# A change to a kernel

A Trainium2 kernel in raw Bass. Each change is traced through the code before it is run; then its result is given, and at the end why.

## The inputs

From the reference program:

~~~python
D_MODEL = 1024
BATCH = 1
SEQ = 512
DEPTH = 2
GRID_W = 64
CTX_LEN = 256
BLK = 128
ROPE_BASE = 10000.0
NORM_EPS = 1e-6
A_HEADS = 8
A_KV_HEADS = 2
A_HD = 64
A_WINDOW = 128
B_HEADS = 4
B_HD = 128
B_CHUNK = 128
B_FORGET_BIAS = 3.0
C_HEADS = 4
C_Q_LORA = 512
C_KV_LORA = 256
C_NOPE = 128
C_ROPE = 64
C_VD = 128
D_HEADS = 4
D_HD = 64
D_VD = 2 * D_HD
N_BRANCH = 4
BRANCH_W = 512
FFN_HIDDEN = ((8 * D_MODEL + 3 * 256 - 1) // (3 * 256)) * 256
IN_SPLITS = (A_HEADS * A_HD, A_KV_HEADS * A_HD, A_KV_HEADS * A_HD,
             B_HEADS * B_HD, B_HEADS * B_HD, B_HEADS * B_HD, 4 * B_HEADS, B_HEADS * B_HD,
             C_Q_LORA, C_KV_LORA, C_ROPE,
             D_HEADS * 2 * D_HD, D_HEADS * 2 * D_HD, D_HEADS * D_VD,
             N_BRANCH * D_MODEL)
IN_OFFSETS = tuple(int(o) for o in np.cumsum(IN_SPLITS)[:-1])
D_IN = sum(IN_SPLITS)
kernel_name = 'hybrid_gated_parallel_mixer_dit'
_drawn_inputs = setup_inputs
def setup_inputs(seed: int = 0) -> dict:
    key = jax.random.key(seed)
    ks = iter(jax.random.split(key, 32))
    f32 = jnp.float32
    def nrm(shape, scale):
        return jax.random.normal(next(ks), shape, f32) * scale
    def gain(shape):
        return 1.0 + nrm(shape, 0.05)
    L = DEPTH
    forget_offset = jnp.repeat(jnp.array([0.0, B_FORGET_BIAS, 0.0, B_FORGET_BIAS], f32), B_HEADS)
    return {
        'x': nrm((BATCH, SEQ, D_MODEL), 1.0),
        'c': nrm((BATCH, D_MODEL), 1.0),
        'ctx': nrm((BATCH, CTX_LEN, D_MODEL), 1.0),
        'c_ctx': nrm((D_MODEL,), 1.0),
        'w_mod': nrm((L, D_MODEL, 6 * D_MODEL), 0.5 * D_MODEL ** -0.5),
        'b_mod': nrm((L, 6 * D_MODEL), 0.01),
        'g_mix_pre': gain((L, D_MODEL)),
        'g_mix_post': gain((L, D_MODEL)),
        'g_ffn_pre': gain((L, D_MODEL)),
        'g_ffn_post': gain((L, D_MODEL)),
        'w_in': nrm((L, D_MODEL, D_IN), D_MODEL ** -0.5),
        'a_sink': nrm((L, A_HEADS), 1.0),
        'b_gate_bias': nrm((L, 4 * B_HEADS), 0.1) + forget_offset,
        'c_g_q': gain((L, C_Q_LORA)),
        'c_g_kv': gain((L, C_KV_LORA)),
        'c_w_uq': nrm((L, C_Q_LORA, C_HEADS * (C_NOPE + C_ROPE)), C_Q_LORA ** -0.5),
        'c_w_uk': nrm((L, C_KV_LORA, C_HEADS * C_NOPE), C_KV_LORA ** -0.5),
        'c_w_uv': nrm((L, C_KV_LORA, C_HEADS * C_VD), C_KV_LORA ** -0.5),
        'd_lam_q1': nrm((L, D_HD), 0.1),
        'd_lam_k1': nrm((L, D_HD), 0.1),
        'd_lam_q2': nrm((L, D_HD), 0.1),
        'd_lam_k2': nrm((L, D_HD), 0.1),
        'd_g_sub': gain((L, D_VD)),
        'w_branch': nrm((L, N_BRANCH, BRANCH_W, D_MODEL), BRANCH_W ** -0.5),
        'w_out': nrm((L, D_MODEL, D_MODEL), D_MODEL ** -0.5),
        'w_gate_up': nrm((L, D_MODEL, 2 * FFN_HIDDEN), D_MODEL ** -0.5),
        'w_down': nrm((L, FFN_HIDDEN, D_MODEL), FFN_HIDDEN ** -0.5),
    }
def setup_inputs(seed=0):
    import zlib
    import numpy as np
    out = dict(_drawn_inputs(seed))
    spreads = {}
    factors = {'a_sink': 200.0,
     'c_g_q': 8.0,
     'c_g_kv': 8.0,
     'd_lam_q1': 5.803,
     'd_lam_k1': 200.0,
     'd_lam_q2': 30.207,
     'd_g_sub': 16.793}
    for name, (base, spread) in spreads.items():
        noise = np.random.default_rng([zlib.crc32(name.encode()), seed]).standard_normal(out[name].shape)
        drawn = base * np.exp(spread * noise) if base else spread * noise
        out[name] = jnp.asarray(drawn.astype(out[name].dtype))
    for name, factor in factors.items():
        out[name] = (out[name] * factor).astype(out[name].dtype)
    return out
~~~

## The kernel

This version passes the check below. Parts that the changes do not touch are left out, as marked.

~~~python
from contextlib import ExitStack
from itertools import chain
import numpy as np
import concourse.bass as bass
from concourse import mybir
ALU = mybir.AluOpType
ACT = mybir.ActivationFunctionType
AX = mybir.AxisListType.X
F32 = mybir.dt.float32
F32R = mybir.dt.float32r
BF16 = mybir.dt.bfloat16
P = 128
D_MODEL, SEQ, CTX_LEN, DEPTH, GRID_W, ROPE_BASE = 1024, 512, 256, 2, 64, 10000.0
TOK = CTX_LEN + SEQ
NT = TOK // P
CT = CTX_LEN // P
KD = D_MODEL // P
# ... lines 18 to 20 left out
HD = 128
C_NOPE, C_ROPE = 128, 64
# ... lines 23 to 25 left out
BW = 512
# ... lines 27 to 39 left out
UNIT = 2048
WT = TOK
# ... lines 42 to 45 left out
    def __init__(self, layer, name, n, nt, kc, lat, x, kind, dst=None):
        self.layer, self.name, self.n, self.nt, self.kc, self.lat = layer, name, n, nt, kc, lat
        self.x, self.kind, self.dst = x, kind, dst
        self.last = self.early = False
        self.halves = 1 if lat else 2
def groups_of(phase):
    kind, _, arg = phase
# ... lines 53 to 59 stand in the diff
    def behind(self, at):
        return [i for i in range(self.per * at, self.per * (at + 1)) if i < self.end - self.first]
    def rest(self, weight_units):
        return range(min(self.per * weight_units, self.end - self.first), self.end - self.first)
def plan():
    phases = [("setup", 0, None), ("load_x", 0, None), ("mod", 0, None)]
# ... lines 66 to 103 left out
    unit = tile = hid = merged = 0
    last = None
# ... lines 106 to 113 left out
    last.last = True
    for before, (kind, _, groups) in zip(phases, phases[1:]):
        if before[0] in ("norm_mix", "norm_ffn", "split_merged"):
# ... lines 117 to 119 left out
    for at, name, l, first, end, tile in ((0, "misc", 0, 8, 15, 4), (0, "d_q", 0, 15, 21, 20), (0, "w_out", 0, 21, 24, 24),
                                          (0, "up0", 1, 0, 11, 0), (1, "misc", 1, 11, 18, 4), (1, "d_q", 1, 18, 24, 20)):
# ... lines 122 to 126 left out
    first = whole if g.name in SQUARED else 1 if peel or g.early else 0
    end = whole - (1 if g.last and g.n % 2 == 0 else 0)
# ... lines 129 to 136 left out
        end = 0
# ... lines 138 to 149 left out
    return sum(fill_quota(l, kind, j) for j in range(i + 1)) // (3 * KD)
# ... lines 151 to 166 left out
def build(nc, x, c, ctx_in, c_ctx, w_mod, b_mod, g_mix_pre, g_mix_post, g_ffn_pre, g_ffn_post, w_in, a_sink,
          b_gate_bias, c_g_q, c_g_kv, c_w_uq, c_w_uk, c_w_uv, d_lam_q1, d_lam_k1, d_lam_q2, d_lam_k2, d_g_sub,
          w_branch, w_out, w_gate_up, w_down, rope_cos, rope_sin, out):
    phases, n_units, background = plan()
    stack = ExitStack()
    with stack:
        def sb(name, shape, dt=F32):
            return stack.enter_context(nc.sbuf_tensor(name, shape, dt))
        def sem(name):
            return stack.enter_context(nc.semaphore(name))
        ident, ones = sb("ident", [P, P]), sb("ones", [P, P])
# ... lines 178 to 182 left out
        silu_c = sb("silu_c", [P, KD, 2])
# ... lines 184 to 189 left out
        lam_s = sb("lam_s", [P, DEPTH, 2])
# ... lines 191 to 194 left out
        mean, root = sb("mean", [P, NT]), sb("root", [P, NT])
# ... lines 196 to 207 left out
        u_base = nc.sbuf_base - 2 * KD * WT * 4
        w_raw = [sb(f"w_raw{i}", [P, UNIT]) for i in range(2)]
        w_hi = [sb(f"w_hi{i}", [P, UNIT], F32R) for i in range(2)]
        w_lo = [sb(f"w_lo{i}", [P, UNIT], F32R) for i in range(2)]
        NX = 33
        space = sb("space", [P, NX, WT])
# ... lines 214 to 225 left out
        mod_ring = [words(0, 3 * UNIT)[:, i * UNIT:(i + 1) * UNIT] for i in range(3)] + \
            [words(16, 5 * UNIT)[:, i * UNIT:(i + 1) * UNIT] for i in range(5)]
        first_part = nc.alloc_sbuf_tensor_at("first_part", [P, 8, 2, 256], F32, offset=u_base)
        def back_raw(bk, slot):
            return words(bk.tile, 2 * UNIT)[:, slot * UNIT:(slot + 1) * UNIT]
        def back_part(bk, slot):
# ... lines 232 to 237 stand in the diff
        c_st = words(29, 2 * HEADS * (HD + 1)).rearrange("p (d h n) -> p d h n", d=2, h=HEADS)
        B_TWO = words(8, 6 * BW).rearrange("p (r s h n) -> p r s h n", r=3, s=2, h=HEADS)
# ... lines 240 to 253 left out
        ps = stack.enter_context(nc.psum_tensor("ps", [P, 8, 512], F32))
# ... lines 255 to 259 left out
        vectors_in, scalars_in, bcast_in = sem("vectors_in"), sem("scalars_in"), sem("bcast_in")
        mod_landed = [sem(f"mod_landed{i}") for i in range(8)]
# ... lines 262 to 267 stand in the diff
        acc_free = [sem("acc_free0"), sem("acc_free1")]
        gate_silu, hid_ready, hid_hi_done, hid_split = (sem("gate_silu"), sem("hid_ready"), sem("hid_hi_done"),
# ... lines 270 to 273 left out
        square_done, square_used, sums_ready = sem("square_done"), sem("square_used"), sem("sums_ready")
        mean_ready, root_ready, diag_ready, rstd_ready = (sem("mean_ready"), sem("root_ready"), sem("diag_ready"),
                                                          sem("rstd_ready"))
        scaled, shifted, split_hi, split_lo = sem("scaled"), sem("shifted"), sem("split_hi"), sem("split_lo")
        h_loaded, h_stored, x_loaded = sem("h_loaded"), sem("h_stored"), [sem(f"x_loaded{t}") for t in range(NT)]
# ... lines 279 to 298 left out
        lf_abs, lf_log, lf_ready, cum_ready = sem("lf_abs"), sem("lf_log"), sem("lf_ready"), sem("cum_ready")
# ... lines 300 to 302 left out
            def did(self, ins):
                ins.then_inc(self.sem, 1)
                self.n += 1
            def wait(self):
                self.eng.wait_ge(self.sem, self.n)
        class Phases:
            def __init__(self, eng):
                self.eng, self.n = eng, 0
            def end(self):
# ... lines 312 to 320 left out
        def toks(lat):
            return LAT if lat else ALL
# ... lines 323 to 344 left out
        def norm_spec(kind, l):
            q = l == DEPTH - 1
            if kind == "norm_mix":
                return [(list(range(8, 16)), KD, False, lambda k, s: gain[:, l, 0, k, s:s + 1],
                         lambda k, s: mod_t[:, l, k, s:s + 1], (u_hi, u_lo), FFN_SCR)]
            if kind == "norm_ffn":
                return [(list(range(0, 8)), KD, q, lambda k, s: gain[:, l, 2, k, s:s + 1],
                         lambda k, s: mod_t[:, l, 24 + k, s:s + 1], (u_hi, u_lo), (16, 17, 18, 19, 20))]
            if kind == "norm_c":
                return [([12, 13], 2, False, lambda k, s: vec[:, l, ROWS["c_g_kv"] + k:ROWS["c_g_kv"] + k + 1],
                         None, (ckv_hi, ckv_lo), (14, 15, 24, 25, 26)),
                        (list(range(8, 12)), 4, q, lambda k, s: vec[:, l, ROWS["c_g_q"] + k:ROWS["c_g_q"] + k + 1],
                         None, (cq_hi, cq_lo), (14, 15, 24, 25, 26))]
            if kind == "post_mix":
                return [(list(range(8, 16)), KD, q, lambda k, s: gain[:, l, 1, k, s:s + 1], None, 0, (16, 17, 18, 19, 20))]
            return [(list(range(0, 8)), KD, q, lambda k, s: gain[:, l, 3, k, s:s + 1], None, 8, FFN_SCR)]
        def squared_before(kind, l):
            return kind != "norm_c"
# ... lines 363 to 443 left out
        def _(sp):
# ... lines 445 to 455 left out
            def load_unit(g, it, s):
# ... lines 457 to 490 left out
                elif name.startswith("uq"):
                    width, first = (C_NOPE, 0) if name == "uq_nope" else (C_ROPE, C_NOPE)
# ... lines 493 to 511 left out
                elif name == "w_out":
                    quarters(r8, w_out[l].rearrange("(k p) n -> p k n", p=P)[:, :, cols(0, 256, 256)])
                else:
                    first = COL["gates"] + D_MODEL * int(name[5]) if name.startswith("gates") else COL[name]
                    first += PARKED1 * P if name == "gates1_rest" else 0
                    quarters(r8, win[:, :, cols(first, 256, 256)])
            groups_in_order = [g for phase in phases for g in groups_of(phase)]
            load_unit(groups_in_order[0], 0, 0)
            tokens = [ctx_in[0, t * P:(t + 1) * P, :] for t in range(CT)] + \
                     [x[0, t * P:(t + 1) * P, :] for t in range(SEQ // P)]
# ... lines 522 to 528 stand in the diff
            rest = []
            def flush():
                while rest:
                    load_back(*rest.pop(0))
            for index, phase in enumerate(phases):
                groups = groups_of(phase)
                bk = background.get(index)
                for g in groups:
                    def unit(it, s):
                        if g is not groups_in_order[0]:
                            load_unit(g, it, s)
                        if bk is not None and isinstance(it, int) and g.u0 - groups[0].u0 + s + 2 * it == 1:
                            sp.wait_ge(others_end, 3 * index)
                            sp.wait_ge(pe_end, index)
# ... lines 543 to 553 left out
                if bk is not None:
                    rest += [(bk, 0, i) for i in bk.rest(sum(g.n for g in groups))]
            sp.wait_ge(out_stored, 16 * (SEQ // P))
# ... lines 557 to 571 stand in the diff
                pe.wait_ge(back_summed, bk.b0 + i + 1 + 2 * bk.per * it)
                for j in range(2):
                    last = part_product(back_part(bk, (bk.b0 + i) % 2), j, 4 * (bk.first + i) + 8 * bk.per * it)
# ... lines 575 to 586 left out
            def early_unit(g):
                pe.wait_ge(w_lo_done, g.u0 + 1)
# ... lines 589 to 596 left out
            def gemm_unit(g, it, s, bk, at):
                slot = (g.u0 + s) % 2
                early = g.early and isinstance(it, int) and 2 * it + s == 0
                if not early:
                    pe.wait_ge(w_lo_done, g.u0 + s + 2 * it + 1)
# ... lines 602 to 613 left out
            def gemm(groups, bk):
                for g in groups:
# ... lines 616 to 619 left out
                        n.ysp += 1
                    pairs(pe, g, lambda it, s: gemm_unit(g, it, s, bk, g.u0 - groups[0].u0), peel=bk is not None)
# ... lines 622 to 643 stand in the diff
                        pe.wait_ge(tr_copied, n.tr - 1)
                    for i, tile in enumerate(src):
# ... lines 646 to 649 left out
            def fill_products(g, fill_bank):
                x_hi, x_lo = X[g.x]
                for v in range(g.n):
                    slot = (g.u0 + v) % 2
                    wv = [w[:, 0:g.kc * g.nt * P].rearrange("p (k n) -> p k n", k=g.kc)
                          for w in (w_hi[slot], w_lo[slot])]
                    pe.wait_ge(w_lo_done, g.u0 + v + 1)
                    for j in range(g.nt):
                        for half in range(g.halves):
# ... lines 659 to 661 left out
                            cols = fill_cols(g, half)
# ... lines 663 to 856 left out
            for index, (kind, l, arg) in enumerate(phases):
                if kind == "gemm":
                    gemm(arg, background.get(index))
                elif kind == "mod":
                    pe.wait_ge(vectors_in, 16 * 10 * DEPTH)
                    for ll in range(DEPTH):
                        nc.tensor.transpose(ps[:, ll, 0:N_ROWS], vec_rows[0:N_ROWS, ll, :],
# ... lines 864 to 878 stand in the diff
                        for half in range(2):
                            i = n.tr
                            if i >= 2:
                                pe.wait_ge(tr_copied, i - 1)
                            for b in range(4):
                                k = 4 * half + b
                                last = nc.tensor.transpose(ps[:, 4 + i % 2, b * P:(b + 1) * P],
                                                           x_tok[:, t, k * P:(k + 1) * P], ident[:, :])
# ... lines 887 to 894 stand in the diff
                        n.hi += sum(spec[1] for spec in norm_spec(kind, l))
                elif kind == "split_merged":
                    early_unit(phases[index + 1][2][0])
                elif kind.startswith("prep_"):
                    if kind != "prep_b":
                        transposes(v_blocks(kind, l))
                    else:
# ... lines 902 to 909 left out
                        nc.tensor.transpose(ps[0:48, 2, 0:P], r_in[:, :].rearrange("p d t h -> p (d t h)"),
                                            ident[:, :]).then_inc(r_turned, 1)
# ... lines 912 to 940 left out
        def _(act):
            ph, n, own = Phases(act), Counts(), Order(act, act_step)
            A = nc.scalar.activation
            def split(g, it, s):
                slot, u = (g.u0 + s + 1) % 2, g.u0 + s + 2 * it + 1
                if isinstance(u, int) and u >= n_units:
                    return
                act.wait_ge(w_landed[slot], 64 * ((g.u0 + s + 1) // 2 + 1) + 64 * it)
                if not (isinstance(u, int) and u < 2):
                    act.wait_ge(acc_ready, g.t0 + g.nt * s + 2 * g.nt * it)
                A(w_hi[slot][:, :], w_raw[slot][:, :], ACT.Copy).then_inc(w_hi_done, 1)
# ... lines 952 to 1025 left out
            def squares(kind, l, spec, following):
                src, chunks, lat, _, shift, dst, scr = spec
                tok = toks(lat)
                if not squared_before(kind, l):
                    for k in range(chunks):
                        square(k, scr, lat, chunk_at(src[k], lat), chunk_at)
                n.sq += chunks - 1
                n.mean += 1
                if kind.startswith("post"):
                    if squares_next(kind, l):
                        for k in range(chunks):
                            act.wait_ge(split_lo, n.low + k + 1)
                            square(k, scr, lat, chunk_at(dst + k, lat), chunk_at)
                    n.low += chunks
                if kind.startswith("post"):
                    n.chunk += chunks
                    return
                if kind != "norm_c":
                    split(following, 0, 0)
                hi, _ = dst
                for k in range(chunks):
                    i = n.chunk
                    act.wait_ge(scaled, i + 1)
                    tmp = space[:, scr[3 + k % 2], :]
                    if shift is None:
                        A(hi[:, k, tok], tmp[:, tok], ACT.Copy).then_inc(split_hi, 1)
                    else:
                        for sg, seg in segments(lat):
                            last = A(hi[:, k, seg], tmp[:, seg], ACT.Identity, bias=shift(k, sg))
                        last.then_inc(split_hi, 1)
                    n.chunk += 1
# ... lines 1057 to 1152 left out
            def mlstm(l, groups):
# ... lines 1154 to 1176 left out
                def exps(k):
# ... lines 1178 to 1186 left out
                    A(b_ex[:, i % 2], b_arg[:, i % 2], ACT.Exp).then_inc(m_ex, 1)
# ... lines 1188 to 1199 left out
                for k, (_, _, want, _) in enumerate(steps):
# ... lines 1201 to 1203 left out
                    if want:
                        act.wait_ge(m_wt, n.lstm_w + 1)
                        A(b_wts, ps[:, 3, :].rearrange("p (h n) -> p h n", h=HEADS), ACT.Copy).then_inc(m_wts, 1)
# ... lines 1207 to 1214 left out
                for tile in range(HEADS):
                    act.wait_ge(acc_free[0], (t0 + 1 + HEADS * halves) // 2)
                    act.wait_ge(acc_free[1], (t0 + HEADS * halves) // 2)
# ... lines 1218 to 1222 left out
            for index, (kind, l, arg) in enumerate(phases):
                if kind == "gemm":
                    gemm(l, arg)
                elif kind == "setup":
                    load_vectors(act, 0)
                    act.wait_ge(w_landed[0], 64)
                    A(w_hi[0][:, :], w_raw[0][:, :], ACT.Copy).then_inc(w_hi_done, 1)
                elif kind == "mod":
                    act.wait_ge(tr_ready, n.tr + DEPTH)
                    for ll in range(DEPTH):
                        A(vec[:, ll, :], ps[:, ll, 0:N_ROWS], ACT.Copy).then_inc(tr_copied, 1)
                    n.tr += DEPTH
                    act.wait_ge(tr_copied, n.tr)
                    own.did(A(silu_c[:, :, 0], vec[:, 0, ROWS["c_ctx"]:ROWS["c_ctx"] + KD], ACT.Silu))
                    own.did(A(silu_c[:, :, 1], vec[:, 0, ROWS["c"]:ROWS["c"] + KD], ACT.Silu))
                    own.wait()
# ... lines 1239 to 1249 stand in the diff
                        act.dma_start(gbias[:, ll, :], b_gate_bias[ll:ll + 1, :].partition_broadcast(P)).then_inc(bcast_in, 16)
                        for i, src in enumerate((d_lam_q1, d_lam_k1, d_lam_q2, d_lam_k2)):
                            act.dma_start(lam_in[:, ll, i, :], src[ll:ll + 1, :].partition_broadcast(P)).then_inc(bcast_in, 16)
                    n.tr += 2 * NT
                elif kind in ("norm_mix", "norm_ffn", "norm_c", "post_mix", "post_ffn"):
# ... lines 1255 to 1257 left out
                    if kind in ("norm_mix", "norm_ffn"):
                        first = 8 if kind == "norm_mix" else 0
                        act.dma_start(h_dram[:, :, :], space[:, first:first + 8, :]).then_inc(h_stored, 16)
# ... lines 1261 to 1265 left out
                elif kind.startswith("prep_"):
                    blocks = v_blocks(kind, l)
                    for i, (srcs, t) in enumerate(blocks):
                        act.wait_ge(tr_ready, n.tr + 1)
                        bank = ps[:, 4 + n.tr % 2, :]
                        if kind == "prep_b" and len(srcs) == 4:
                            A(vaug[:, t, :, 0:HD], bank.rearrange("p (h n) -> p h n", h=HEADS),
                              ACT.Copy).then_inc(tr_copied, 1)
                        elif kind == "prep_b":
                            A(gates[:, t, :], bank[:, 0:16], ACT.Copy).then_inc(tr_copied, 1)
                        elif kind == "prep_a":
                            A(av_tok[:, t, :], bank[:, 0:P], ACT.Copy).then_inc(tr_copied, 1)
                        else:
                            A(v_tok[:, t, :], bank, ACT.Copy).then_inc(tr_copied, 1)
                        n.tr += 1
                    if kind == "prep_b":
                        act.wait_ge(lf_abs, DEPTH + l + 1)
                        own.did(A(ls[:, :, :, :], ls[:, :, :, :], ACT.Exp, scale=-1.0))
                        own.wait()
                        A(ls[:, :, :, :], ls[:, :, :, :], ACT.Ln, bias=1.0).then_inc(lf_log, 1)
# ... lines 1286 to 1291 left out
                elif kind == "gate_b":
                    n.tr += NT - (CT if l == DEPTH - 1 else 0)
                    tok = toks(l == DEPTH - 1)
                    for slot in range(2):
                        act.wait_ge(g_stored[slot], 16 * ((n.staged + 1 - slot) // 2))
# ... lines 1297 to 1311 left out
        def _(dve):
            ph, n, own = Phases(dve), Counts(), Order(dve, dve_step)
            V = nc.vector
            def split(g, it, s):
                slot, u = (g.u0 + s + 1) % 2, g.u0 + s + 2 * it + 1
                if isinstance(u, int) and u >= n_units:
                    return
                dve.wait_ge(w_hi_done, u + 1)
                V.tensor_tensor(w_lo[slot][:, :], w_raw[slot][:, :], w_hi[slot][:, :].bitcast(F32),
                                ALU.subtract).then_inc(w_lo_done, 1)
            def gemm_unit(g, it, s, bk, at):
# ... lines 1323 to 1328 left out
                for j in range(g.nt):
                    t = g.t0 + g.nt * s + j
                    if g.kind == "swiglu" and j == 1:
# ... lines 1332 to 1337 left out
                        dve.sem_inc(acc_free[t % 2], 1)
                    elif g.kind == "add":
                        dve.wait_ge(acc_ready, t + 1 + g.nt * 2 * it)
                        dst = tile_at(dst_tile(g, it, s, j), g.lat)
                        V.tensor_tensor(dst, dst, acc(t % 2, g.lat), ALU.add).then_inc(acc_free[t % 2], 1)
                    elif g.kind == "merge":
                        i, _ = g.dst
                        tile = g.nt * (2 * it + s) + j
                        dve.wait_ge(acc_ready, t + 1)
                        if i == 1:
                            dve.wait_ge(acc_free[0], (g.t0 + 1) // 2)
                            dve.wait_ge(acc_free[1], g.t0 // 2)
# ... lines 1350 to 1358 left out
                        dve.sem_inc(acc_free[t % 2], 1)
            def scalars():
                dve.wait_ge(bcast_in, 16 * 6 * DEPTH)
                own.did(V.tensor_scalar(nsink[:, :, :], sink[:, :, :], -1.0, None, ALU.mult))
                for ll in range(DEPTH):
                    own.did(V.tensor_tensor(lam_in[:, ll, 0:4:2, :], lam_in[:, ll, 0:4:2, :],
                                            lam_in[:, ll, 1:4:2, :], ALU.mult))
                    own.wait()
                    V.reduce_sum(lam_s[:, ll, :], lam_in[:, ll, 0:4:2, :], AX).then_inc(lf_abs, 1)
            def chunk_sums(part, raw, unit):
                for k in range(KD):
                    if k:
                        dve.wait_ge(sum_step, 2 * KD * unit + 2 * k)
                    for sg in range(2):
                        w = raw[:, k * 256:(k + 1) * 256]
                        if k == 0:
                            ins = V.tensor_scalar(part[:, sg], w, silu_c[:, 0, sg:sg + 1], None, ALU.mult)
                        else:
                            ins = V.scalar_tensor_tensor(part[:, sg], w, silu_c[:, k, sg:sg + 1], part[:, sg],
                                                         ALU.mult, ALU.add)
                        ins.then_inc(sum_step, 1)
                dve.wait_ge(sum_step, 2 * KD * unit + 2 * KD)
            def back_sums(bk, it, i):
                q = bk.b0 + i + 2 * bk.per * it
                slot = (bk.b0 + i) % 2
# ... lines 1384 to 1394 stand in the diff
                                                ("g_ffn_post", 5))):
                    if not first < (m + 1) * KD <= end:
                        continue
                    md = mod_t[:, ll, m * KD:(m + 1) * KD, :]
                    if m in (1, 4):
                        own.did(V.tensor_scalar(gain[:, ll, gi], md, 1.0, None, ALU.add))
                        own.wait()
                        md = gain[:, ll, gi]
                    gv = vec[:, ll, ROWS[name]:ROWS[name] + KD].unsqueeze(2).to_broadcast([P, KD, 2])
                    own.did(V.tensor_tensor(gain[:, ll, gi], md, gv, ALU.mult))
                own.wait()
            def add_square(k, scr, lat):
                if k == 0:
                    return
                dve.wait_ge(square_done, n.sq + n.mean + k + 1)
                if k > 1:
# ... lines 1411 to 1433 stand in the diff
                    (1, slice(TOK // 2, TOK), ps[:, 7, 0:TOK // 2])]
# ... lines 1435 to 1717 left out
                n.lstm += len(steps)
            n.lstm_m = 0
# ... lines 1720 to 1726 stand in the diff
                if kind == "gemm":
                    bk = background.get(index)
                    for g in arg:
                        def unit(it, s):
# ... lines 1731 to 1735 left out
                            if isinstance(it, int):
                                ropes(arg, g.u0 - arg[0].u0 + 2 * it + s)
                        pairs(dve, g, unit, peel=bk is not None)
                    for i in bk.rest(sum(g.n for g in arg)) if bk is not None else ():
                        back_sums(bk, 0, i)
                elif kind == "setup":
                    dve.wait_ge(w_hi_done, 1)
                    V.tensor_tensor(w_lo[0][:, :], w_raw[0][:, :], w_hi[0][:, :].bitcast(F32),
                                    ALU.subtract).then_inc(w_lo_done, 1)
                elif kind == "mod":
                    n.tr += DEPTH
# ... lines 1747 to 1757 stand in the diff
                        own.did(V.tensor_tensor(neg_lam[:, ll:ll + 1], lam_s[:, ll, 1:2], lam_s[:, ll, 0:1],
                                                ALU.subtract))
# ... lines 1760 to 1764 left out
                elif kind == "load_x":
                    for t in range(NT):
                        for half in range(2):
                            dve.wait_ge(tr_ready, n.tr + 1)
                            V.tensor_copy(space[:, 8 + 4 * half:12 + 4 * half, t * P:(t + 1) * P],
                                          ps[:, 4 + n.tr % 2, :].rearrange("p (k n) -> p k n", k=4)).then_inc(
                                              tr_copied, 1)
# ... lines 1772 to 1778 stand in the diff
                        dve.wait_ge(tr_copied, n.tr)
                        own.did(V.tensor_tensor(gates[:, :, :], gates[:, :, :],
                                                gbias[:, l, :].unsqueeze(1).to_broadcast([P, NT, 16]), ALU.add))
# ... lines 1782 to 1785 left out
                        dve.sem_inc(lf_abs, 1)
# ... lines 1787 to 1791 left out
                        dve.sem_inc(lf_ready, 1)
# ... lines 1793 to 1799 left out
                        dve.sem_inc(r_ready, 1)
# ... lines 1801 to 1820 left out
                elif kind == "split_merged":
                    tok = toks(l == DEPTH - 1)
# ... lines 1823 to 1837 left out
        def _(pool):
            ph, n, own = Phases(pool), Counts(), Order(pool, pool_step)
            G = nc.gpsimd
            def gemm(groups):
                if groups[-1].name == "branch1":
                    tok = toks(groups[0].lat)
                    for h in range(HEADS):
                        n.ysp += 1
                        pool.wait_ge(y_hi_done, n.ysp)
                        G.tensor_tensor(y_lo[:, h, tok], space[:, 16 + h, tok], y_hi[:, h, tok].bitcast(F32),
                                        ALU.subtract).then_inc(y_split, 1)
                kind = ROPES_OF.get(groups[0].name)
                if kind is not None:
                    cos, _, _, t2 = rope_space(kind)
                    n.ropes_in += 32
                    pool.wait_ge(rope_in, n.ropes_in)
                    first = n.rope
# ... lines 1855 to 1863 left out
                for g in groups:
                    if g.kind == "merge" and g.dst[0] != 1:
                        tok = toks(g.lat)
# ... lines 1867 to 1872 left out
                    if g.kind == "swiglu":
                        def body(it, s):
                            hid = g.h0 + s + 2 * it
                            k = s + 2 * it
                            tok = toks(g.lat)
# ... lines 1878 to 1880 left out
                            G.tensor_copy(hid_hi[:, kk, tok], src).then_inc(hid_hi_done, 1)
                            pool.wait_ge(hid_hi_done, hid + 1)
# ... lines 1883 to 1895 stand in the diff
                for k in range(chunks if kind.startswith("post") else 0):
                    pool.wait_ge(scaled, n.chunk + k + 1)
                    G.tensor_tensor(space[:, dst + k, tok], space[:, dst + k, tok], space[:, scr[3 + k % 2], tok],
                                    ALU.add).then_inc(split_lo, 1)
                n.chunk += chunks
            def mlstm(l):
# ... lines 1902 to 1904 left out
                for k, (d, ch, want, first) in enumerate(steps):
                    if want:
# ... lines 1907 to 1913 left out
                            own.wait()
                            G.tensor_tensor(h_out, h_out, b_num[:, :, 0:HD], ALU.add).then_inc(m_h, 1)
# ... lines 1916 to 1922 stand in the diff
                    own.did(G.memset(mask[:, :, :], 0.0))
# ... lines 1924 to 1932 left out
                                                base=0, pattern=[[-sign, P]], channel_multiplier=sign))
                    own.wait()
# ... lines 1935 to 1945 stand in the diff
                    for _ in range(len(attend_jobs(l, arg[0])) // HEADS):
# ... lines 1947 to 1978 left out
~~~

## The check

Each version is built for the chip and then run in the instruction-level simulator with its race detector on. The run must end, and the outputs must be finite and agree with the reference within bounds. A version can fail by a data race, a semaphore race, a deadlock, NaN or inf, wrong values, a read of memory that it has not written, or a refusal by the build. The simulator fills memory that was never written with NaN and refuses most reads of bytes that still belong to an earlier tile.

## Change 1, to the kernel above

~~~diff
--- before.py
+++ after.py
@@ -53,7 +53,8 @@
     return arg if kind in ("gemm", "mlstm") else [arg[1]] if kind == "attend" else []
 PARKED1 = 6
 SQUARED = ("w_out", "down1")
-PE_MOD = 4
+MOD_DVE = (2, 4)
+MOD_PE = (0, 1, 3, 5, 6, 7)
 class Background:
     def __init__(self, layer, first, end, per, b0, tile):
         self.layer, self.first, self.end, self.per, self.b0, self.tile = layer, first, end, per, b0, tile
@@ -232,6 +233,7 @@
             return words(bk.tile, 2 * UNIT + 1024)[:, 2 * UNIT + slot * 512:2 * UNIT + slot * 512 + 512].rearrange(
                 "p (s n) -> p s n", s=2)
         vec_rows = space[:, 29, WT - DEPTH * P:WT].rearrange("p (l n) -> p l n", l=DEPTH)
+        mod_rows = nc.alloc_sbuf_tensor_at("mod_rows", [P, 2048], F32, offset=u_base + 4096 * 4)
         x_tok = nc.alloc_sbuf_tensor_at("x_tok", [P, NT, D_MODEL], F32, offset=u_base + KD * WT * 4)
         vaug = words(20, NT * HEADS * (HD + 1)).rearrange("p (t h n) -> p t h n", t=NT, h=HEADS)
         hacc = words(4, NT * BW).rearrange("p (t n) -> p t n", t=NT)
@@ -262,6 +264,7 @@
         back_landed = [sem(f"back_landed{i}") for i in range(2)]
         back_summed, back_used, first_summed = sem("back_summed"), sem("back_used"), sem("first_summed")
         sum_step = sem("sum_step")
+        row_ready, row_copied = sem("row_ready"), sem("row_copied")
         w_landed = [sem(f"w_landed{i}") for i in range(2)]
         w_hi_done, w_lo_done = sem("w_hi_done"), sem("w_lo_done")
         acc_ready = sem("acc_ready")
@@ -522,7 +525,6 @@
             for t in range(NT):
                 sp.dma_start(x_tok[:, t, :], tokens[t]).then_inc(x_loaded[t], 16)
             load_vectors(sp, 1)
-            sp.wait_ge(vectors_in, 16 * 10 * DEPTH)
             for i in range(8):
                 sp.dma_start(mod_ring[i].rearrange("p (k n) -> p k n", k=KD), mod_cols(0, i * 256)).then_inc(
                     mod_landed[i], 16)
@@ -557,15 +559,22 @@
         @block.tensor
         def _(pe):
             ph, n = Phases(pe), Counts()
-            def mod_product(unit, j, cols):
+            def mod_product(at, i):
                 for k in range(KD):
-                    last = nc.tensor.matmul(ps[:, 7, cols], unit[:, k * 256 + j * P:k * 256 + (j + 1) * P],
-                                            silu_c[:, k, :], start=k == 0, stop=k == KD - 1)
-                return last
-            def part_product(part, j, at):
+                    last = nc.tensor.matmul(ps[0:2, at % 4, 0:256], silu_c[:, k, :],
+                                            mod_ring[i][:, k * 256:(k + 1) * 256], start=k == 0, stop=k == KD - 1)
+                last.then_inc(row_ready, 1)
+            def mod_columns(at):
+                pe.wait_ge(row_copied, at + 1)
+                for j in range(2):
+                    col = 4 * MOD_PE[at] + 2 * j
+                    nc.tensor.transpose(ps[:, 5, col:col + 2],
+                                        mod_rows[0:2, MOD_PE[at] * 256 + j * P:MOD_PE[at] * 256 + (j + 1) * P],
+                                        ident[0:2, 0:2])
+            def part_product(part, j, at, bank=7):
                 for s in range(2):
                     col = 2 * j + s + at
-                    last = nc.tensor.matmul(ps[:, 7, slice(col, col + 1) if isinstance(col, int) else bass.ds(col, 1)],
+                    last = nc.tensor.matmul(ps[:, bank, slice(col, col + 1) if isinstance(col, int) else bass.ds(col, 1)],
                                             part[:, s, j * P:(j + 1) * P], ones[:, 0:1], start=True, stop=True)
                 return last
             def back_unit(bk, it, i):
@@ -622,22 +631,24 @@
                 if bk is not None:
                     for i in bk.rest(sum(g.n for g in groups) - 1):
                         back_unit(bk, 0, i)
-            def squares(spec):
-                for src, chunks, lat, *rest in spec:
-                    n.sq += chunks - 1
-                    pe.wait_ge(square_used, n.sq)
-                    if n.mean:
-                        pe.wait_ge(mean_ready, n.mean)
-                    for t in range(CT if lat else 0, NT):
-                        last = nc.tensor.matmul(ps[:, 4, t:t + 1], space[:, rest[-1][2], t * P:(t + 1) * P],
-                                                ones[:, 0:1], start=True, stop=True)
-                    last.then_inc(sums_ready, 1)
-                    n.mean += 1
-                    pe.wait_ge(diag_ready, n.mean)
-                    for b, a0, a1 in ([(0, CTX_LEN, TOK)] if lat else [(0, 0, TOK // 2), (1, TOK // 2, TOK)]):
-                        last = nc.tensor.matmul(ps[:, 6 + b, 0:a1 - a0], ones[:, :], space[:, rest[-1][2], a0:a1],
-                                                start=True, stop=True)
-                    last.then_inc(rstd_ready, 1)
+            def sums(spec):
+                src, chunks, lat, *rest = spec
+                n.sq += chunks - 1
+                pe.wait_ge(square_used, n.sq)
+                if n.mean:
+                    pe.wait_ge(mean_ready, n.mean)
+                for t in range(CT if lat else 0, NT):
+                    last = nc.tensor.matmul(ps[:, 4, t:t + 1], space[:, rest[-1][2], t * P:(t + 1) * P],
+                                            ones[:, 0:1], start=True, stop=True)
+                last.then_inc(sums_ready, 1)
+                n.mean += 1
+            def spread(spec):
+                src, chunks, lat, *rest = spec
+                pe.wait_ge(diag_ready, n.mean)
+                for b, a0, a1 in ([(0, CTX_LEN, TOK)] if lat else [(0, 0, TOK // 2), (1, TOK // 2, TOK)]):
+                    last = nc.tensor.matmul(ps[:, 6 + b, 0:a1 - a0], ones[:, :], space[:, rest[-1][2], a0:a1],
+                                            start=True, stop=True)
+                last.then_inc(rstd_ready, 1)
             def transposes(blocks):
                 for src, t in blocks:
                     if n.tr >= 2:
@@ -864,15 +875,21 @@
                                             ident[0:N_ROWS, 0:N_ROWS]).then_inc(tr_ready, 1)
                     n.tr += DEPTH
                     pe.wait_ge(scalars_in, 1)
-                    for i in range(8):
+                    spec = norm_spec("norm_mix", 0)[0]
+                    for at, i in enumerate(MOD_PE):
                         pe.wait_ge(mod_landed[i], 16)
-                        if i >= PE_MOD:
-                            pe.wait_ge(first_summed, i - PE_MOD + 1)
+                        mod_product(at, i)
+                        if at:
+                            mod_columns(at - 1)
+                        if at == 1:
+                            sums(spec)
+                        if at == 3:
+                            spread(spec)
+                    for at, i in enumerate(MOD_DVE):
+                        pe.wait_ge(first_summed, at + 1)
                         for j in range(2):
-                            if i < PE_MOD:
-                                mod_product(mod_ring[i], j, slice(4 * i + 2 * j, 4 * i + 2 * j + 2))
-                            else:
-                                part_product(first_part[:, i, :, :], j, 4 * i)
+                            part_product(first_part[:, i, :, :], j, 4 * i, 5)
+                    mod_columns(len(MOD_PE) - 1)
                 elif kind == "load_x":
                     for t in range(NT):
                         pe.wait_ge(x_loaded[t], 16)
@@ -887,8 +904,9 @@
                             last.then_inc(tr_ready, 1)
                             n.tr += 1
                 elif kind in ("norm_mix", "norm_ffn", "norm_c", "post_mix", "post_ffn"):
-                    for spec in norm_spec(kind, l):
-                        squares([spec])
+                    for spec in norm_spec(kind, l) if index > 3 else ():
+                        sums(spec)
+                        spread(spec)
                     if kind in ("norm_mix", "norm_ffn"):
                         early_unit(phases[index + 1][2][0])
                     elif kind == "norm_c":
@@ -1239,11 +1257,16 @@
                     act.sem_inc(scalars_in, 1)
                     for k in range(KD):
                         square(k, FFN_SCR, False, chunk_at(8 + k, False), chunk_at)
-                    for ll in range(DEPTH):
-                        act.wait_ge(lf_abs, ll + 1)
-                        own.did(A(lam_s[:, ll, :], lam_s[:, ll, :], ACT.Exp))
-                    own.wait()
-                    act.sem_inc(scalars_in, 1)
+                    for at, i in enumerate(MOD_PE):
+                        act.wait_ge(row_ready, at + 1)
+                        A(mod_rows[0:2, i * 256:(i + 1) * 256], ps[0:2, at % 4, 0:256],
+                          ACT.Copy).then_inc(row_copied, 1)
+                        if at == 3:
+                            for ll in range(DEPTH):
+                                act.wait_ge(lf_abs, ll + 1)
+                                own.did(A(lam_s[:, ll, :], lam_s[:, ll, :], ACT.Exp))
+                            own.wait()
+                            act.sem_inc(scalars_in, 1)
                 elif kind == "load_x":
                     for ll in range(DEPTH):
                         act.dma_start(sink[:, ll, :], a_sink[ll:ll + 1, :].partition_broadcast(P)).then_inc(bcast_in, 16)
@@ -1384,11 +1407,11 @@
                 if not isinstance(it, int) or q >= 2:
                     dve.wait_ge(back_used, q - 1)
                 dve.wait_ge(back_landed[slot], 16 * ((bk.b0 + i) // 2 + 1) + 16 * bk.per * it)
-                chunk_sums(back_part(bk, slot), back_raw(bk, slot), 8 - PE_MOD + q)
+                chunk_sums(back_part(bk, slot), back_raw(bk, slot), len(MOD_DVE) + q)
                 dve.sem_inc(back_summed, 1)
-            def modulation(ll, first, end):
+            def modulation(ll, first, end, bank=7):
                 own.did(V.tensor_tensor(mod_t[:, ll, first:end],
-                                        ps[:, 7, 2 * first:2 * end].rearrange("p (f s) -> p f s", s=2),
+                                        ps[:, bank, 2 * first:2 * end].rearrange("p (f s) -> p f s", s=2),
                                         vec[:, ll, first:end].unsqueeze(2).to_broadcast([P, end - first, 2]), ALU.add))
                 own.wait()
                 for gi, (name, m) in enumerate((("g_mix_pre", 1), ("g_mix_post", 2), ("g_ffn_pre", 4),
@@ -1411,23 +1434,33 @@
                     dve.wait_ge(square_used, n.sq + k - 1)
                 total = space[:, scr[2], toks(lat)]
                 V.tensor_tensor(total, total, space[:, scr[k % 2], toks(lat)], ALU.add).then_inc(square_used, 1)
-            def norm(kind, l, spec, following):
-                src, chunks, lat, gn, shift, dst, scr = spec
-                tok = toks(lat)
-                diag = space[:, scr[2], :].rearrange("p (t n) -> p t n", t=NT)
+            def norm_mean(spec):
+                src, chunks, lat, *_ = spec
                 t0 = CT if lat else 0
-                for k in range(0 if squared_before(kind, l) else chunks):
-                    add_square(k, scr, lat)
                 n.sq += chunks - 1
                 dve.wait_ge(sums_ready, n.mean + 1)
                 V.tensor_scalar(mean[:, t0:], ps[:, 4, t0:NT], 1.0 / (chunks * P), EPS, ALU.mult,
                                 ALU.add).then_inc(mean_ready, 1)
                 n.mean += 1
-                if following is not None:
-                    split(following, 0, 0)
+            def norm_diag(spec):
+                lat, scr = spec[2], spec[6]
+                t0 = CT if lat else 0
+                diag = space[:, scr[2], :].rearrange("p (t n) -> p t n", t=NT)
                 dve.wait_ge(root_ready, n.mean)
                 V.tensor_tensor(diag[:, t0:], ident[:, :].unsqueeze(1).to_broadcast([P, NT - t0, P]),
                                 root[:, t0:].unsqueeze(2).to_broadcast([P, NT - t0, P]), ALU.mult).then_inc(diag_ready, 1)
+            def norm(kind, l, spec, following, made):
+                src, chunks, lat, gn, shift, dst, scr = spec
+                tok = toks(lat)
+                for k in range(0 if squared_before(kind, l) else chunks):
+                    add_square(k, scr, lat)
+                if not made:
+                    norm_mean(spec)
+                    if following is not None:
+                        split(following, 0, 0)
+                    norm_diag(spec)
+                elif following is not None:
+                    split(following, 0, 0)
                 dve.wait_ge(rstd_ready, n.mean)
                 parts = [(1, LAT, ps[:, 6, 0:SEQ])] if lat else [
                     (0, CTX, ps[:, 6, 0:CTX_LEN]), (1, slice(CTX_LEN, TOK // 2), ps[:, 6, CTX_LEN:TOK // 2]),
@@ -1720,7 +1753,7 @@
             n.lstm_w = 0
             for index, (kind, l, arg) in enumerate(phases):
                 if kind == "norm_mix" and l == 0:
-                    modulation(0, 0, 16)
+                    modulation(0, 0, 16, 5)
                 bk = background.get(index - 1)
                 if bk is not None:
                     modulation(bk.layer, 2 * bk.first, 2 * bk.end)
@@ -1747,11 +1780,15 @@
                     for k in range(KD):
                         add_square(k, FFN_SCR, False)
                     dve.wait_ge(scalars_in, 1)
-                    for i in range(PE_MOD, 8):
+                    spec = norm_spec("norm_mix", 0)[0]
+                    norm_mean(spec)
+                    for at, i in enumerate(MOD_DVE):
                         dve.wait_ge(mod_landed[i], 16)
-                        chunk_sums(first_part[:, i, :, :], mod_ring[i], i - PE_MOD)
+                        chunk_sums(first_part[:, i, :, :], mod_ring[i], at)
                         dve.sem_inc(first_summed, 1)
-                    scalars()
+                        if at == 0:
+                            norm_diag(spec)
+                            scalars()
                     dve.wait_ge(scalars_in, 2)
                     for ll in range(DEPTH):
                         lam_init = 0.8 - 0.6 * float(np.exp(-0.3 * ll))
@@ -1772,7 +1809,8 @@
                             n.tr += 1
                 elif kind in ("norm_mix", "norm_ffn", "norm_c", "post_mix", "post_ffn"):
                     for spec in norm_spec(kind, l):
-                        norm(kind, l, spec, phases[index + 1][2][0] if kind in ("norm_mix", "norm_ffn") else None)
+                        norm(kind, l, spec, phases[index + 1][2][0] if kind in ("norm_mix", "norm_ffn") else None,
+                             index == 3)
                 elif kind.startswith("prep_"):
                     n.tr += len(v_blocks(kind, l))
                     if kind == "prep_b":
@@ -1883,13 +1921,16 @@
                             G.tensor_tensor(hid_lo[:, kk, tok], src, hid_hi[:, kk, tok].bitcast(F32),
                                             ALU.subtract).then_inc(hid_split, 1)
                         pairs(pool, g, body)
-            def norm(kind, l, spec):
-                src, chunks, lat, _, _, dst, scr = spec
-                tok = toks(lat)
+            def roots():
                 n.mean += 1
                 pool.wait_ge(mean_ready, n.mean)
                 G.tensor_tensor(root[:, :], mean[:, :], half_neg[:, 0:1].to_broadcast([P, NT]),
                                 ALU.pow).then_inc(root_ready, 1)
+            def norm(kind, l, spec, made):
+                src, chunks, lat, _, _, dst, scr = spec
+                tok = toks(lat)
+                if not made:
+                    roots()
                 if kind.startswith("post"):
                     n.h_in += 1
                     pool.wait_ge(h_loaded, 16 * n.h_in)
@@ -1916,7 +1957,7 @@
                         n.lstm_w += 1
                 n.lstm += len(steps)
             n.lstm_w = 0
-            for kind, l, arg in phases:
+            for index, (kind, l, arg) in enumerate(phases):
                 if kind == "setup":
                     own.did(G.memset(ident[:, :], 0.0))
                     own.did(G.memset(ones[:, :], 1.0))
@@ -1935,11 +1976,13 @@
                     own.did(G.tensor_copy(ident_b[:, :], ident[:, :]))
                     own.did(G.tensor_copy(mask_b[:, :, :], mask[:, :, :]))
                     own.wait()
+                elif kind == "mod":
+                    roots()
                 elif kind == "gemm":
                     gemm(arg)
                 elif kind in ("norm_mix", "norm_ffn", "norm_c", "post_mix", "post_ffn"):
                     for spec in norm_spec(kind, l):
-                        norm(kind, l, spec)
+                        norm(kind, l, spec, index == 3)
                 elif kind == "mlstm":
                     mlstm(l)
                 elif kind == "attend" and arg[0] == "d":
~~~

### Trace

1. Hunks in order.
- `MOD_DVE = (2, 4)`, `MOD_PE = (0, 1, 3, 5, 6, 7)` replace `PE_MOD`.
- `mod_rows`: [P, 2048] F32 at `u_base + 16384`.
- Semaphores `row_ready`, `row_copied`.
- SP: the `vectors_in` wait before the eight `mod_ring` loads is removed.
- PE: `mod_product` now gives [2, 256] rows in banks 0-3; `mod_columns` transposes rows into bank 5; `part_product` takes a bank.
- PE: `squares` becomes `sums` (bank 4) and `spread` (banks 6, 7).
- PE mod: new loop, with `sums` at trip 1 and `spread` at trip 3; the norm at index 3 skips both.
- ACT mod: row copies, with the lambda exponentials after copy 3.
- DVE: unit offset `len(MOD_DVE)`; `modulation` takes a bank; `norm` is split, and `norm_mean`, `norm_diag` and `scalars` run in mod.
- Pool: `roots` runs in mod; the norm at index 3 skips it.

2. Memory of `mod_rows`. `first_part` is 8*2*256*4 = 16384 bytes from `u_base`, so `mod_rows` spans 16384 to 24576. `x_tok` starts at 8*768*4 = 24576. The three abut without overlap. The old region held 49152 bytes, so nothing grows. The bytes alias the upper chunks of `u_hi`, if that tensor fills the first half (its definition is left out). ACT writes `u_hi` in norm_mix only after `scaled`, which DVE produces after it has read the modulation in bank 5.

3. Removed SP wait. Could the ring loads hit `vec_rows`? Ring slots 0-2 take `words(0, 6144)`, tiles 0-7. Slots 3-7 take `words(16, 10240)`, words 12288 to 22528, ending at column 256 of tile 29. `vec_rows` is tile 29, columns 512 to 768. No overlap. Tiles 8-15, the x chunks, are also outside. PE keeps its own `pe.wait_ge(vectors_in, 16 * 10 * DEPTH)` before it transposes the vectors. Each ring slot has its own `mod_landed[i]`, so no counts mix. The removed wait covered only the vector loads, so it gave no protection from other engines' earlier phases.

4. Operands of the row product. `silu_c[:, k, :]` is [128, 2] stationary, the ring slice [128, 256] is moving, and the output `ps[0:2, at % 4, 0:256]` is [2, 256] F32, 1 KiB in one bank. All eight k run with no matmul in between, `start` at k = 0. The Trainium skill's PSUM page says that a first matmul clears the bits of the whole bank in the written quadrant; no other open group lives in that bank, so the sum holds. `silu_c` is ready by `scalars_in` 1, which ACT gives after `own.wait()`.

5. Bank reuse 0-3. Vector transposes used banks 0 and 1; ACT waits `tr_copied` at 14 (12 from load_x plus 2) before `scalars_in` 1, so trip 0 writes bank 0 after the copy. Trip 4 returns to bank 0: trip 3's `mod_columns(2)` had already waited `row_copied` 3, beyond copy 0. Trip 5 uses bank 1, whose copy 1 is covered too. The final `mod_columns(5)` waits 6, so later users of these banks find all the ACT reads finished.

6. The transposes. Input `mod_rows[0:2, i*256 + j*128 ...]` is [2, 128], the identity is [2, 2], the output [128, 2] at column 4i+2j. Feature f = 2i+j wants columns 2f and 2f+1: equal. For i = 7, j = 1, columns 30 and 31. ACT writes `mod_rows` at the same `i * 256`. DVE units 2 and 4 write columns 8-11 and 16-19 by `2 * j + s + at`. Together all 32 columns of bank 5 are written, and `modulation(0, 0, 16, 5)` reads 0:32. The stream order s = 0 for `c_ctx` and 1 for `c` is that of `silu_c` in both paths. These are F32 transposes, so the skill's two-slot warning for narrow elements does not apply.

7. Bank 5 and bank 4 against load_x copies. Does the first write of bank 5 follow DVE's last copy out? `mod_columns(0)` waits `row_copied` 1, from ACT after its wait for `tr_copied` 14. Bank 4 is first written by `sums` at trip 1, later on PE than that same wait. Both closed.

8. Sums. `n.sq` becomes 7; `pe.wait_ge(square_used, 7)` meets the seven increments of `add_square` k = 1..7. DVE `norm_mean` waits `sums_ready` 1, reads bank 4, increments `mean_ready`; Pool `roots` waits 1 and increments `root_ready`; DVE `norm_diag` waits `root_ready` 1 and overwrites `scr[2]`. PE has already read the total there, because `sums_ready` sits on the last matmul and TensorE completes matmuls in program order by the skill's TensorE page. `spread` waits `diag_ready` 1 and fills banks 6 and 7.

9. Is there a cycle? PE trip 1 needs ring slots, ACT copy 0 and the DVE squares. DVE then needs `sums_ready`, given in trip 1; unit 2 needs only `mod_landed[2]`; the diagonal needs Pool; `scalars` needs broadcast DMAs. PE trip 3 needs `row_copied` 3 and the diagonal, neither behind ACT's wait after copy 3. ACT after copy 3 waits `lf_abs` 1 and 2, from `scalars`, which needs nothing from PE after trip 1. PE trip 5 waits copy 4, reached once `lf_abs` arrives. DVE's `scalars_in` 2 follows both chunk sums. The chain has no loop.

10. Do banks 6 and 7 survive until the norm? Mod writes moved to bank 5, and the background products, which keep bank 7, start with later gemms. The deferred DVE read waits `rstd_ready` with `n.mean` = 1. Bank 7 being no longer the mod bank is what allows `spread` early.

11. Could `early_unit` in norm_mix write bank 5 while DVE reads it? Its banks are in left-out lines. PE counts `n.hi` by the norm's chunks, and its input planes depend on `scaled`, which DVE issues after `modulation` and its `own.wait()`. No printed line shows an overlap. DVE's reading of PE's mod results at the start of norm_mix depends on `ph.end()`, which is left out; the old bank 7 read had the same need, and PE still performs all these writes inside the mod phase, so the change leaves the need as it was.

12. Counters. `sum_step` units: mod uses 0 and 1, background starts at 2+q; 2*8*2 = 32 increments have then been made, matching `2 * KD * unit`. PE, DVE and Pool advance `n.mean` in mod and skip it at index 3; DVE and PE `n.sq` reach 7 once. ACT advances in norm_mix as before. Phases are setup 0, load_x 1, mod 2, so the first norm_mix at 3 fits `index == 3` if nothing is inserted in left-out plan lines. `norm_c` keeps add_square, then mean, then diagonal. Pool's loop now enumerates, so `index` exists.

13. DVE neighbours. `add_square` 7 to `norm_mean` goes through PE. `chunk_sums` ends with a wait for its own `sum_step`, so the `first_summed` increment follows completion. `scr[2]` must lie outside the ring, since `total` was already accumulated there while ring data was live. `mean` and `root` are written over all six columns before Pool and DVE read them.

14. Weighing. No fault follows from the printed lines. The riskiest new access is the row pass through banks 0-3 and bank 5, closed by `pe.wait_ge(row_copied, at + 1)`. The remaining doubt lies in left-out lines such as `ph.end()` and the scratch tile numbers. The forecast is a pass.

Verdict before the run: it passes the check (chance of passing: 85 in 100).

### Result

The version passed the check. It also gave the right result on a Trainium2 chip.

## Why change 1 passed

A near version failed with a data race:

~~~text
PsumBankConflict: PSUM bank conflict (core 0): Activation READ(ps) and the earlier PE WRITE(ps) both use PSUM bank 0, partitions 0-31, and nothing orders them: the earlier instruction is PE instruction #66 and engine Activation is only synchronized with PE instructions through #58.
Prior Instruction I-1459 :  PE Matmult out=[dt.float32@ps_set+256:[[4096, 2], [1, 256]]] in=[dt.float32@space_set+3840:[[25344, 128], [1, 256]], dt.float32@silu_c_set+14:[[16, 128], [1, 2]]] start_tensor_calc=False stop_tensor_calc=True tile_size=(128, 32) tile_position=(0, 0)  update:S[row_ready]++1
[cut]
~~~

From that version to this one (the hunks that bear on the fault; 7 others are left out):

~~~diff
--- before.py
+++ after.py
@@ -561,7 +560,7 @@
         def _(pe):
             ph, n = Phases(pe), Counts()
-            def mod_product(i):
+            def mod_product(at, i):
                 for k in range(KD):
-                    last = nc.tensor.matmul(ps[0:2, i // 2, i % 2 * 256:i % 2 * 256 + 256], silu_c[:, k, :],
+                    last = nc.tensor.matmul(ps[0:2, at % 4, 0:256], silu_c[:, k, :],
                                             mod_ring[i][:, k * 256:(k + 1) * 256], start=k == 0, stop=k == KD - 1)
                 last.then_inc(row_ready, 1)
@@ -880,5 +879,5 @@
                     for at, i in enumerate(MOD_PE):
                         pe.wait_ge(mod_landed[i], 16)
-                        mod_product(i)
+                        mod_product(at, i)
                         if at:
                             mod_columns(at - 1)
@@ -1259,5 +1260,5 @@
                     for at, i in enumerate(MOD_PE):
                         act.wait_ge(row_ready, at + 1)
-                        A(mod_rows[0:2, i * 256:(i + 1) * 256], ps[0:2, i // 2, i % 2 * 256:i % 2 * 256 + 256],
+                        A(mod_rows[0:2, i * 256:(i + 1) * 256], ps[0:2, at % 4, 0:256],
                           ACT.Copy).then_inc(row_copied, 1)
                         if at == 3:
~~~

The easiest place to break was the row pass in banks 0-3. PE issues `mod_product(at, i)` before `mod_columns(at - 1)`. When it writes row `at` it has therefore waited only for `row_copied` at - 1, and ACT may still be reading row at - 1. What keeps this safe is `ps[0:2, at % 4, 0:256]` on both engines: neighbouring rows lie in different banks. A bank returns after four trips; by trip 4, `mod_columns(2)` has waited `row_copied` 3, past the copy out of bank 0.

The near version used `ps[0:2, i // 2, i % 2 * 256:i % 2 * 256 + 256]`, so i = 0 and i = 1 shared bank 0. The message names a PE write at `ps_set+256` with `stop_tensor_calc=True` that increments `row_ready`. That is the last matmul of i = 1, #66. ACT is synchronized through #58, eight matmuls earlier, likely the last of i = 0. ACT's copy of row 0 could meet the writes of row 1, at disjoint columns of one bank.

The rule comes from the message and from the Trainium skill's PSUM page: two engines on one bank and quadrant collide whatever the address. The order in the printed `MOD_PE` alone would not cure this, since 0 and 1 are neighbours in it (not run).

The trace in hindsight. The forecast was right. Step 5 decided it: it proved the reuse of banks 0 and 1 by recounting `row_copied`, and its bank numbers imply the separation of neighbouring rows. It did not spell out that PE writes row `at` while row at - 1 may still be being copied, which is the near version's failure. Steps 6, 8, 9 and 12 recount correctly: columns 30 and 31, seven `square_used`, no loop, 32 `sum_step`.



Steps 2, 11, 12 and 13 rested partly on left-out lines: the place of `u_hi`, `ph.end()`, the phase list and the scratch tiles. The passing run shows no fault from these in the simulator, and the chip run gave the right result.

To carry over. When one engine writes PSUM rows in a stream while another copies them out, list the bank of each row together with the copy the writer has waited for. Consecutive rows in two halves of one bank, in one quadrant, collide unless a wait stands between them.
